# A change to a kernel

A Trainium2 kernel in Tile for eight cores. Each change is traced through the code before it is run; then its result is given, and at the end why.

## The inputs

From the reference program:

~~~python
D_MODEL = 1024
BATCH = 1
SEQ = 256
DEPTH = 1
DEC_BATCH = 1
DEC_SEQ = 1024
PAST_LEN = 128
H_RET = 4
DK_RET = 128
DV_RET = 128
RET_CHUNK = 128
H_HG = 4
DK_HG = 128
DV_HG = 128
HG_CHUNK = 64
N_EXPERTS = 16
CAPACITY_FACTOR = 2
D_EXPERT = 2048
ROPE_BASE = 10000.0
NORM_EPS = 1e-6
RET_QK = H_RET * DK_RET
RET_V = H_RET * DV_RET
HG_K = H_HG * DK_HG
HG_V = H_HG * DV_HG
COL_SIZES = [RET_QK, RET_QK, RET_V, RET_V, HG_K, HG_V, HG_K, HG_K, HG_V, D_MODEL, D_MODEL]
D_IN = int(sum(COL_SIZES))
kernel_name = "hybrid_bidir_retention_hgrn2_ec_moe"
_drawn_inputs = setup_float32
def setup_float32(seed: int = 0) -> dict:
    key = jax.random.key(0)
    ks = jax.random.split(key, 24)
    nrm = lambda k, shape, scale: jax.random.normal(k, shape, jnp.float32) * scale
    gain = lambda k, shape: 1.0 + 0.01 * jax.random.normal(k, shape, jnp.float32)
    L, D = DEPTH, D_MODEL
    return {
        "x_prompt": nrm(ks[0], (BATCH, SEQ, D), 1.0),
        "x_sample": nrm(ks[1], (DEC_BATCH, DEC_SEQ, D), 1.0),
        "c_prompt": nrm(ks[2], (BATCH, D), 1.0),
        "c_sample": nrm(ks[3], (DEC_BATCH, D), 1.0),
        "w_ada": nrm(ks[4], (L, D, 6 * D), 0.5 * D ** -0.5),
        "b_ada": nrm(ks[5], (L, 6 * D), 0.01),
        "g_pre1": gain(ks[6], (L, D)),
        "g_post1": gain(ks[7], (L, D)),
        "w_in": nrm(ks[8], (L, D, D_IN), D ** -0.5),
        "gn_ret": gain(ks[9], (L, RET_V)),
        "gn_hg": gain(ks[10], (L, HG_V)),
        "lb_logits": nrm(ks[11], (L + 1, HG_K), 0.5),
        "w_br_ret": nrm(ks[12], (L, RET_V, D), RET_V ** -0.5),
        "w_br_hg": nrm(ks[13], (L, HG_V, D), HG_V ** -0.5),
        "w_out": nrm(ks[14], (L, D, D), D ** -0.5),
        "g_pre2": gain(ks[15], (L, D)),
        "g_post2": gain(ks[16], (L, D)),
        "w_router": nrm(ks[17], (L, D, N_EXPERTS), D ** -0.5),
        "w_gate": nrm(ks[18], (L, N_EXPERTS, D, D_EXPERT), D ** -0.5),
        "w_up": nrm(ks[19], (L, N_EXPERTS, D, D_EXPERT), D ** -0.5),
        "w_down": nrm(ks[20], (L, N_EXPERTS, D_EXPERT, D), D_EXPERT ** -0.5),
    }
def setup_float32(seed=0):
    import zlib
    import numpy as np
    out = dict(_drawn_inputs(seed))
    spreads = {}
    factors = {'g_pre1': 2.843,
     'g_post1': 3.163,
     'gn_ret': 6.272,
     'gn_hg': 5.029,
     'g_pre2': 2.682,
     'g_post2': 8.0}
    for name, (base, spread) in spreads.items():
        noise = np.random.default_rng([zlib.crc32(name.encode()), seed]).standard_normal(out[name].shape)
        drawn = base * np.exp(spread * noise) if base else spread * noise
        out[name] = __import__('jax').numpy.asarray(drawn.astype(out[name].dtype))
    for name, factor in factors.items():
        out[name] = (out[name] * factor).astype(out[name].dtype)
    return out
def setup_inputs():
    return {k: jnp.asarray(v).astype(jnp.bfloat16) for k, v in setup_float32(0).items()}
~~~

## The kernel

This version passes the check below. Parts that the changes do not touch are left out, as marked.

~~~python
import numpy as np
from concourse import mybir, bass, tile
from concourse.kernels.custom_comms.mesh import tile_mesh_reducescatter_device
from concourse.kernels.custom_comms.operand import DstId, remote_transfer
from concourse.libnrt import (
    TRN2_NUM_CORES_PER_NODE,
    PhysicalAddress,
    get_dma_mask_from_physical,
    logical_to_physical_core_id,
)
F32 = mybir.dt.float32
BF = mybir.dt.bfloat16
F16 = mybir.dt.float16
I32 = mybir.dt.int32
I16 = mybir.dt.int16
A = mybir.AluOpType
AF = mybir.ActivationFunctionType
G8 = [list(range(8))]
EPS = 1e-6
NT = 1680
def input_shard_spec():
    e8 = (None, ("core_a", "core_b", "hbm"), None, None)
    return {
        "x_prompt": (None, "hbm", None),
        "x_sample": (None, "hbm", None),
        "w_gate": e8,
        "w_up": e8,
        "w_down": e8,
    }
def _tables():
    tab = np.zeros((8, 128, NT), np.float32)
    inv = 1.0 / (np.float32(10000.0) ** (np.arange(64, dtype=np.float32) / np.float32(64)))
    for pid in range(8):
# ... lines 34 to 37 left out
        T = tab[pid]
# ... lines 39 to 49 left out
        for n in range(4):
            T[:, 1665 + n] = np.exp(lg * 128 * (n if t else 3 - n))
        T[:, 1672] = np.exp(lg * (127 - i)) * sc
        T[:, 1673] = np.exp(lg * i) * sc
        T[:, 1674] = np.exp(lg * 128)
        T[:, 1675] = 1.0 if t else -1.0
        T[:, 1676] = -T[:, 1675]
    p = np.arange(128)
# ... lines 58 to 67 left out
    for g in range(8):
        R = 2 * (g % 4) + g // 4
# ... lines 70 to 85 left out
def kernel(tc, ins, outs):
# ... lines 87 to 95 left out
    V, S, PE, PO, SP = nc.vector, nc.scalar, nc.tensor, nc.gpsimd, nc.sync
    es = ExitStack()
    def ag(dst, src, pat):
        with tc.collective(replica_groups=G8, shared_outs=[dst], sems=1) as cc:
            inc = cc.remote_dma_broadcast_einops(dst, src, remote_sem=cc.sems[0], repeat=pat)
            cc.wait_inc(cc.sems[0], inc, acquire=[dst])
    def pair(dst, src):
        with tc.collective(replica_groups=G8, shared_outs=[dst], sems=2) as cc:
            passed = cc.remote_sem_update_broadcast(cc.sems[1]).ins
            for arm in tc.SwitchCoreId([mybir.EngineType.Pool], n=4 * TRN2_NUM_CORES_PER_NODE):
                _p2p(cc, arm, arm.logical ^ 1, [(src, dst, 8)])
            cc.wait_inc(cc.sems[0], 8, acquire=[dst])
            cc.wait_inc(cc.sems[1], passed.remote_sem_inc(), acquire=[dst])
    with es:
        per = es.enter_context(tc.tile_pool(name="per", bufs=1))
        ps = es.enter_context(tc.tile_pool(name="ps", bufs=1, space=bass.MemoryType.PSUM))
        w1s, mes, zes = ExitStack(), ExitStack(), ExitStack()
        w1 = w1s.enter_context(tc.tile_pool(name="w1", bufs=1, side="right"))
        wzp = zes.enter_context(tc.tile_pool(name="wzp", bufs=1, side="right"))
        fr = mes.enter_context(tc.tile_pool(name="fr", bufs=1))
        def pst(tag, bufs, shape=(128, 512), dt=F32):
            return ps.tile(list(shape), dt, name=tag, tag=tag, bufs=bufs)
        def psS(shape=(128, 512), dt=F32):
            return pst("s", 3, shape, dt)
        def psP(shape=(128, 512), dt=F32):
            return pst("p", 2, shape, dt)
        def mt(nme, shape=(128, 640), dt=F32, tag=None, bufs=1):
            return fr.tile(list(shape), dt, name=nme, tag=tag or nme, bufs=bufs)
        vr = mt("vr", (100, 128), BF)
        rows = [("c_prompt", 0, 8), ("c_sample", 8, 8), ("g_pre1", 16, 8), ("g_post1", 24, 8),
                ("g_pre2", 32, 8), ("g_post2", 40, 8), ("b_ada", 48, 48)]
        for n, (nm, r, c) in enumerate(rows):
            (SP, S)[n % 2].dma_start(out=vr[r:r + c, :], in_=ins[nm][:, :].rearrange("a (r p) -> (a r) p", p=128))
        S.dma_start(out=vr[96:97, :], in_=ins["gn_ret"][:, bass.ds(h * 128, 128)])
        SP.dma_start(out=vr[97:98, :], in_=ins["gn_hg"][:, bass.ds(h * 128, 128)])
        S.dma_start(out=vr[98:100, :], in_=ins["lb_logits"][:, bass.ds(h * 128, 128)])
        cst = per.tile([128, 514], F32, name="cst")
        PO.dma_start(out=cst[:], in_=cstd[:, :])
        IDF, ONF = cst[:, 0:128], cst[:, 128:256]
        xt = mt("xt", (128, 5, 1024), BF)
# ... lines 136 to 147 left out
        def lw(*nms):
            for nme in nms:
                SP.dma_start(out=wh[:, :, slot[nme], :], in_=wiv[:, :, bass.ds(h * 128 + gcol[nme], 128)])
        lw("ff")
        wz = wzp.tile([128, 8, 2048], BF, name="wz")
        wbr = w1.tile([128, 2, 4, 1024], BF, name="wbr")
        wo = w1.tile([128, 8, 1024], BF, name="wo")
        wr = per.tile([128, 8, 16], BF, name="wr")
        IDB = per.tile([128, 128], BF, name="IDB")
        V.tensor_copy(out=IDB[:], in_=IDF)
        IDH = per.tile([128, 128], F16, name="IDH")
        V.tensor_copy(out=IDH[:], in_=IDF)
        ONB = per.tile([128, 128], BF, name="ONB")
        V.tensor_copy(out=ONB[:], in_=ONF)
        eps = per.tile([128, 1], F32, name="eps")
# ... lines 163 to 165 left out
        vc = per.tile([128, 100], F32, name="vc")
        V.tensor_copy(out=vc[:], in_=pv[:])
# ... lines 168 to 170 left out
        V.tensor_scalar(out=cs[:], in0=cs[:], scalar1=0.5, scalar2=0.5, op0=A.mult, op1=A.add)
        V.tensor_tensor(out=cs[:], in0=cs[:], in1=vc[:, 0:16], op=A.mult)
        ch = mt("ch", (128, 8, 4), F16)
        csv = cs[:].rearrange("p (s k) -> p k s", s=2)
        V.tensor_copy(out=ch[:, :, 0:2], in_=csv)
        V.tensor_tensor(out=ch[:, :, 2:4], in0=csv, in1=ch[:, :, 0:2], op=A.subtract)
        lb = per.tile([128, 4], F32, name="lb")
        V.tensor_tensor(out=lb[:, 3:4], in0=vc[:, 98:99], in1=vc[:, 99:100], op=A.subtract)
        S.activation(out=lb[:, 0:1], in_=lb[:, 3:4], func=AF.Tanh, scale=0.5)
        V.tensor_scalar(out=lb[:, 1:2], in0=lb[:, 0:1], scalar1=-0.25, scalar2=0.25, op0=A.mult, op1=A.add)
        V.tensor_scalar(out=lb[:, 2:3], in0=lb[:, 0:1], scalar1=0.25, scalar2=-0.25, op0=A.mult, op1=A.add)
        V.tensor_scalar(out=lb[:, 3:4], in0=lb[:, 0:1], scalar1=0.25, scalar2=0.75, op0=A.mult, op1=A.add)
        FSC, NFSC, FBI = lb[:, 1:2], lb[:, 2:3], lb[:, 3:4]
        gq = per.tile([128, 2], F32, name="gq")
        V.tensor_scalar(out=gq[:], in0=vc[:, 96:98], scalar1=0.25, scalar2=None, op0=A.mult)
        mods = per.tile([128, 48, 2], F32, name="mods")
        def late_loads(pay):
            dep = pay[0:1, 0, 0:1]
            def ld(out, in_, corner):
                V.tensor_copy(out=corner, in_=dep)
                SP.dma_start(out=out, in_=in_)
            def lwd(*nms):
                for nme in nms:
                    ld(wh[:, :, slot[nme], :], wiv[:, :, bass.ds(h * 128 + gcol[nme], 128)], wh[0:1, 0, slot[nme], 0:1])
# ... lines 195 to 223 left out
        s1 = per.tile([128, 8, 2], F32, name="s1")
        b82 = lambda x: x.unsqueeze(2).to_broadcast([128, 8, 2])
        V.scalar_tensor_tensor(out=s1[:], in0=mods[:, 8:16, :], scalar=1.0, in1=b82(gpre1), op0=A.add, op1=A.mult)
        sh1 = mods[:, 0:8, :]
# ... lines 228 to 230 left out
        for j in range(5):
            if j % 2:
                V.scalar_tensor_tensor(out=jk2[:], in0=xt[:, j, :], scalar=1.0, in1=xt[:, j, :], op0=A.mult, op1=A.mult, accum_out=ss[:, j:j + 1])
            else:
                S.activation(out=jk[:], in_=xt[:, j, :], func=AF.Square, accum_out=ss[:, j:j + 1])
        def rstd_small(dst, src, scale, n):
            S.activation(out=dst, in_=src, func=AF.Sqrt, scale=scale, bias=eps[0:n, :])
            V.reciprocal(out=dst, in_=dst)
# ... lines 239 to 241 left out
        V.tensor_copy(out=rsh[:], in_=rs[:])
        rshf = mt("rshf", (128, 5))
        V.tensor_copy(out=rshf[:], in_=rsh[:])
        rsl = mt("rsl", (128, 5))
        V.tensor_tensor(out=rsl[:], in0=rs[:], in1=rshf[:], op=A.subtract)
        DG = mt("DG", (128, 5, 2, 128), F16, tag="PB")
# ... lines 248 to 262 left out
        V.tensor_copy(out=hT[:, :, 0:128], in_=h32[:])
        V.tensor_tensor(out=hl[:], in0=h32[:], in1=hT[:, :, 0:128], op=A.subtract)
        for k in range(8):
# ... lines 266 to 269 left out
            if k % 2 == 0:
                S.activation(out=hT[:, k, 128:640], in_=pq[:], func=AF.Identity, scale=s1[:, k, 1:2], bias=sh1[:, k, 1:2])
            else:
                V.tensor_scalar(out=hT[:, k, 128:640], in0=pq[:], scalar1=s1[:, k, 1:2], scalar2=sh1[:, k, 1:2], op0=A.mult, op1=A.add)
        ho = w1.tile([128, 8, 160], F16, name="ho")
        hol = w1.tile([128, 8, 32], F16, name="hol")
        V.tensor_copy(out=ho[:, :, 0:32], in_=hT[:, :, bass.ds(h * 32, 32)])
        V.tensor_copy(out=ho[:, :, 32:160], in_=hT[:, :, bass.ds(h * 128 + 128, 128)])
        V.tensor_copy(out=hol[:], in_=hl[:, :, bass.ds(h * 32, 32)])
        sz = w1.tile([128, 8, 2, 128], F16, name="sz")
        szp = w1.tile([128, 8, 2, 32], F32, name="szp")
# ... lines 281 to 293 left out
        def proj(nme):
            a, b = psS(), psP((128, 128))
            i = slot[nme]
            for k in range(8):
                w = wh[:, k, i, :]
                PE.matmul(a[:], w, hT[:, k, 128:640], start=(k == 0), stop=(k == 7))
                PE.matmul(b[:], w, hT[:, k, 0:128], start=(k == 0), stop=False)
                PE.matmul(b[:], w, hl[:, k, :], start=False, stop=(k == 7))
            return a, b
        def rot(nme, tag):
            a, b = proj(nme)
            r = mt("r" + nme, tag=tag)
            sw = mt("sw" + nme, tag="sw")
            for (o, src) in ((0, b), (128, a)):
                n = src.shape[-1]
                S.activation(out=sw[0:64, o:o + n], in_=src[64:128, :], func=AF.Copy)
                S.activation(out=sw[64:128, o:o + n], in_=src[0:64, :], func=AF.Copy)
                V.tensor_tensor(out=r[:, o:o + n], in0=src[:], in1=tab[:, o:o + n], op=A.mult)
            PO.tensor_tensor(out=sw[:], in0=sw[:], in1=tab[:, 640:1280], op=A.mult)
            V.tensor_tensor(out=r[:], in0=r[:], in1=sw[:], op=A.add)
            return r
        PP = mt("PP", (128, 2, 641))
        V.memset(PP[:, :, 0:1], 0.0)
        K1, sig, SG = {}, {}, {}
        for nme, sl in (("ff", 1), ("fb", 0)):
# ... lines 319 to 322 left out
            kx = mt("k" + nme)
            PO.tensor_scalar(out=kx[:], in0=sg[:], scalar1=NFSC, scalar2=FSC, op0=A.mult, op1=A.add)
            K1[sl], sig[sl] = kx, sg
        for nme in ("gr", "gh"):
# ... lines 327 to 340 left out
        VT = mt("VT", (128, 2, 5, 256), tag="wa")
# ... lines 342 to 344 left out
        for j in range(5):
            pn = psS((128, 256))
            for k in range(8):
                w2 = wh[:, k, 1:3, :].rearrange("p a c -> p (a c)")
                PE.matmul(pn[:], hT[:, k, j * 128:j * 128 + 128], w2, start=(k == 0), stop=(k == 7 and j > 0))
                if j == 0:
                    PE.matmul(pn[:], hl[:, k, :], w2, start=False, stop=(k == 7))
            S.activation(out=Vc[:, j, :], in_=pn[:, 0:128], func=AF.Copy, accum_out=vm[:, j:j + 1])
            V.tensor_copy(out=In[:, j, :], in_=pn[:, 128:256])
        V.tensor_scalar(out=vm[:], in0=vm[:], scalar1=1.0 / 128, scalar2=None, op0=A.mult)
        V.tensor_tensor(out=Vc[:], in0=Vc[:], in1=vm[:].unsqueeze(2).to_broadcast([128, 5, 128]), op=A.subtract)
        V.tensor_scalar(out=Vf[:, :, 0:128], in0=Vc[:], scalar1=tab[:, 1672:1673], scalar2=None, op0=A.mult)
        V.tensor_scalar(out=Vf[:, :, 128:256], in0=Vc[:], scalar1=tab[:, 1673:1674], scalar2=None, op0=A.mult)
# ... lines 358 to 361 left out
        KH, QE = {}, {}
        for sl in (1, 0):
# ... lines 364 to 369 left out
            dk = mt(f"dk{sl}")
            sgn = 1.0 if sl == 1 else -1.0
            if sl == 1:
                V.tensor_scalar(out=dk[:], in0=d[:], scalar1=-75.0, scalar2=None, op0=A.max)
                V.tensor_scalar(out=d[:], in0=d[:], scalar1=75.0, scalar2=None, op0=A.min)
            else:
                V.tensor_scalar(out=dk[:], in0=d[:], scalar1=75.0, scalar2=None, op0=A.min)
                V.tensor_scalar(out=d[:], in0=d[:], scalar1=-75.0, scalar2=None, op0=A.max)
            S.activation(out=dk[:], in_=dk[:], func=AF.Exp, scale=-sgn)
            S.activation(out=d[:], in_=d[:], func=AF.Exp, scale=sgn)
            PO.tensor_tensor(out=dk[:], in0=dk[:], in1=K1[sl][:], op=A.mult)
            KH[sl], QE[sl] = dk, d
        mid2 = PP[:, :, 32:640:64]
        V.tensor_tensor(out=e1[:], in0=mid2, in1=PP[:, :, 0:640:64], op=A.subtract)
        V.tensor_tensor(out=e2[:], in0=PP[:, :, 64:641:64], in1=mid2, op=A.subtract)
        V.tensor_tensor(out=gg[:], in0=PP[:, :, 96:640:64], in1=PP[:, :, 32:576:64], op=A.subtract)
# ... lines 386 to 392 left out
        E = mt("E", (128, 2, 4, 128))
        KN = mt("KN", (128, 5, 128))
# ... lines 395 to 405 left out
        V.tensor_copy(out=E[:, :, 0, :], in_=TB[:, 0, :].rearrange("p (a b) -> p a b", a=2))
        V.tensor_copy(out=Rf[:, 2, :], in_=TB[:, 1, 0:128])
        for j in (2, 3, 4):
            o = Rf[:, j + 1, :] if j < 4 else E[:, 0, 1, :]
            V.scalar_tensor_tensor(out=o, in0=Rf[:, j, :], scalar=gC, in1=TB[:, j, 0:128], op0=A.mult, op1=A.add)
        V.tensor_copy(out=Rb[:, 3, :], in_=TB[:, 4, 128:256])
        for j in (3, 2, 1):
            o = Rb[:, j - 1, :] if j > 1 else E[:, 1, 1, :]
            V.scalar_tensor_tensor(out=o, in0=Rb[:, j, :], scalar=gC, in1=TB[:, j, 128:256], op0=A.mult, op1=A.add)
        SS = mt("SS", (128, 2, 10, 128), tag="xt")
        kn = {}
        for sl in (1, 0):
            kn[sl] = mt(f"kn{sl}", (128, 5, 128))
            for j in range(5):
                pk = psP((128, 128))
                PE.transpose(pk[:], KH[sl][:, j * 128:j * 128 + 128], IDF)
                if j % 2:
                    V.tensor_copy(out=kn[sl][:, j, :], in_=pk[:])
                else:
                    S.activation(out=kn[sl][:, j, :], in_=pk[:], func=AF.Copy)
        TP = [psP((128, 2, 128)) for _ in range(2)]
        TS = {1: [pst("ys", 2, (128, 4, 128)) for _ in range(2)], 0: [psS((128, 4, 128)) for _ in range(2)]}
        tmat = lambda sl, c: TP[c][:, sl, :] if c < 2 else TS[sl][c % 2][:, c // 2 - 1, :]
        for c in range(10):
            r = slice(64 * (c % 2), 64 * (c % 2) + 64)
            for sl in (1, 0):
                c_ = c if sl == 1 else (1 - c if c < 2 else 11 - c)
                r = slice(64 * (c_ % 2), 64 * (c_ % 2) + 64)
                PE.matmul(tmat(sl, c_), kn[sl][r, c_ // 2, :], In[r, c_ // 2, :], start=True, stop=True)
# ... lines 435 to 437 left out
        for seg, cc_ in (("p", [0, 1]), ("s", list(range(2, 10)))):
            for n in range(len(cc_)):
                for sl in (1, 0):
                    c = cc_[n] if sl == 1 else cc_[-1 - n]
                    pk = tmat(sl, c)
                    U = mt(f"U{sl}", (128, 128), tag=f"U{sl}", bufs=2)
                    if n == 0:
                        V.tensor_copy(out=U[:], in_=pk)
                    else:
                        pc, pU = st8[sl]
                        gi = min(c, pc)
# ... lines 449 to 451 left out
                    if n == len(cc_) - 1:
                        ee = (e2 if sl == 1 else e1)[:, sl, c:c + 1]
                        V.tensor_scalar(out=E[:, 1 - sl, 2 + (seg == "s"), :], in0=U[:], scalar1=ee, scalar2=None, op0=A.mult)
        snd = mt("snd", (128, 512), tag="kn0")
        V.tensor_copy(out=snd[:], in_=E[:, bass.ds(t, 1), :, :].rearrange("p a b c -> p (a b c)"))
# ... lines 457 to 460 left out
        QBF = mt("QBF", (128, 2, 640), tag="wa")
        QC = mt("QC", tag="KN")
        t5 = lambda o: tab[:, o:o + 128].unsqueeze(1).to_broadcast([128, 5, 128])
        v5 = lambda x: x.rearrange("p (a b) -> p a b", a=5)
        V.tensor_tensor(out=v5(QBF[:, 1, :]), in0=v5(qr[:]), in1=t5(1408), op=A.mult)
        V.tensor_tensor(out=v5(QBF[:, 0, :]), in0=v5(qr[:]), in1=t5(1536), op=A.mult)
        V.tensor_tensor(out=v5(QC[:]), in0=v5(QBF[:, bass.ds(t, 1), :].rearrange("p a b -> p (a b)")),
                        in1=tab[:, 1664:1669].unsqueeze(2).to_broadcast([128, 5, 128]), op=A.mult)
        QCH = mt("QCH", tag="kn1")
        PPf = PP[:].rearrange("p a b -> p (a b)")
        rf = mt("rf", (128, 2))
        V.tensor_copy(out=rf[:, 0:1], in_=PPf[:, bass.ds(t * 513 + 128, 1)])
        V.tensor_copy(out=rf[:, 1:2], in_=PPf[:, bass.ds(t * 129 + 640, 1)])
        V.tensor_scalar(out=rf[:], in0=rf[:], scalar1=tab[:, 1676:1677], scalar2=None, op0=A.mult)
        V.tensor_copy(out=QCH[:], in_=PPf[:, bass.ds(t * 642, 640)])
# ... lines 476 to 479 left out
        V.tensor_tensor(out=QCH[:], in0=QCH[:], in1=qh[:], op=A.mult)
        PT = mt("PT", (128, 5, 128), tag="sw")
        pp = psS()
        pp0 = psP((128, 128))
        for j in range(5):
            o = pp0[:] if j == 0 else pp[:, (j - 1) * 128:j * 128]
            PE.matmul(o, kr[:, j * 128:j * 128 + 128], qr[:, j * 128:j * 128 + 128], start=True, stop=True)
        V.tensor_tensor(out=PT[:, 0, :], in0=pp0[:], in1=tab[:, 1280:1408], op=A.mult)
        V.tensor_tensor(out=PT[:, 1:5, :], in0=pp[:].rearrange("p (a b) -> p a b", a=4),
                        in1=tab[:, 1280:1408].unsqueeze(1).to_broadcast([128, 4, 128]), op=A.mult)
# ... lines 490 to 494 left out
        for sl, po in ((1, pf), (0, pb)):
            for c in range(10):
# ... lines 497 to 499 left out
                if sl == 1:
                    PE.matmul(po[b0:b0 + 64, n, 32:64], kh[:, c0:c0 + 64], qe[:, hi], start=True, stop=True)
                    PE.matmul(po[b0:b0 + 32, n, 0:32], kh[:, lo], qe[:, lo], start=True, stop=True)
                    PE.matmul(po[b0 + 32:b0 + 64, n, 0:32], kh[:, hi], zz[:], start=True, stop=True)
                else:
                    PE.matmul(po[b0:b0 + 64, n, 0:32], kh[:, c0:c0 + 64], qe[:, lo], start=True, stop=True)
                    PE.matmul(po[b0 + 32:b0 + 64, n, 32:64], kh[:, hi], qe[:, hi], start=True, stop=True)
                    PE.matmul(po[b0:b0 + 32, n, 32:64], kh[:, lo], zz[:], start=True, stop=True)
        PB = mt("PB", (128, 5, 128))
        V.memset(PB[:], 0.0)
        mb = lambda o: cst[:, o:o + 64].unsqueeze(1).to_broadcast([128, 5, 64])
        V.tensor_tensor(out=PH2[:], in0=pb[:], in1=mb(320), op=A.mult)
        for b0 in (0, 64):
# ... lines 513 to 517 left out
        yp = pst("yp", 1, (128, 256))
        yro = lambda j: yp[:, 0:128] if j == 0 else yrs[:, (j - 1) * 128:j * 128]
        yho = lambda j: yp[:, 128:256] if j == 0 else yhs[:, (j - 1) * 128:j * 128]
        for j in range(5):
            o, qs = yro(j), slice(j * 128, j * 128 + 128)
# ... lines 523 to 525 left out
            if 1 <= j <= 3:
                PE.matmul(o, Rb[:, j, :], QBF[:, 0, qs], start=False, stop=False)
            PE.matmul(o, Sin[:, 0 if j == 0 else 1, :], QC[:, qs], start=False, stop=True)
        for n in range(5):
            o = yho(n)
            PE.matmul(o, In[:, n, :], PB[:, n, :], start=True, stop=False)
            for c in (2 * n, 2 * n + 1):
# ... lines 533 to 536 left out
                if c not in (1, 9):
                    PE.matmul(oc, SS[:, 0, c, :], QE[0][:, qs], start=False, stop=False)
            PE.matmul(o, Sin[:, 2 if n == 0 else 3, :], QCH[:, n * 128:n * 128 + 128], start=False, stop=True)
        yb = mt("yb", (128, 8, 384), F16, tag="wh")
        PO.memset(yb[:], 0.0)
        ybv = yb[:].rearrange("p (h t) f -> p t h f", t=2)[:, bass.ds(t, 1), :, :].rearrange("p a h f -> p (a h) f")
        RT = mt("RT", (128, 10))
# ... lines 544 to 553 left out
            V.scalar_tensor_tensor(out=sg[:, 0:128], in0=sg[:, 0:128], scalar=gq[:, m:m + 1], in1=yp[:, po:po + 128], op0=A.mult, op1=A.mult)
            V.scalar_tensor_tensor(out=sg[:, 128:640], in0=sg[:, 128:640], scalar=gq[:, m:m + 1], in1=ys[:], op0=A.mult, op1=A.mult)
        for m, nme in enumerate(("gr", "gh")):
            pr = psS()
            pr0 = psP((128, 128))
            for j in range(5):
                o = pr0[:] if j == 0 else pr[:, (j - 1) * 128:j * 128]
                PE.matmul(o, RT[:, 5 * m + j:5 * m + j + 1].to_broadcast([128, 128]), IDF, start=True, stop=True)
            sg = SG[nme]
            h4 = lambda x: x.rearrange("p (h f) -> p h f", h=4)
            V.tensor_tensor(out=sg[:, 0:128], in0=sg[:, 0:128], in1=pr0[:], op=A.mult)
            yhi = mt(f"yhi{m}", (128, 128), F16)
            V.tensor_copy(out=yhi[:], in_=sg[:, 0:128])
            V.tensor_copy(out=ybv[:, :, m * 160:m * 160 + 32], in_=h4(yhi[:]))
            V.tensor_tensor(out=ybv[:, :, 320 + m * 32:352 + m * 32], in0=h4(sg[:, 0:128]), in1=h4(yhi[:]), op=A.subtract)
            V.tensor_tensor(out=ybv[:, :, m * 160 + 32:m * 160 + 160], in0=h4(sg[:, 128:640]), in1=h4(pr[:]), op=A.mult)
        zes.close()
        yrp = w1s.enter_context(tc.tile_pool(name="yrp", bufs=1, side="right"))
        yr = yrp.tile([128, 8, 384], F16, name="yr")
        with tc.collective(replica_groups=G8, shared_outs=[yr[:]], sems=1) as cc:
            inc = cc.remote_dma_broadcast_einops(yr[:], yb[:], remote_sem=cc.sems[0], rearrange="R p S f -> S p R f")
            cc.wait_inc(cc.sems[0], inc, acquire=[yr[:]])
        mes.close()
        ma = es.enter_context(tc.tile_pool(name="ma", bufs=1))
        x1n = ma.tile([128, 2, 1024], F32, name="x1n")
        gp2n = ma.tile([128, 2, 1024], F16, name="gp2n")
        chunks = {}
        def load_chunk(pool, tag, e, kind, q, dep=None):
            tl = pool.tile([128, 4096], BF, name=f"{kind}{e}{q}", tag=tag, bufs=1)
            if dep is not None:
                V.tensor_copy(out=tl[0:1, 0:1], in_=dep)
            if kind == "d":
                v = tl[:].rearrange("p (k c) -> p k c", k=4)
                src = ins["w_down"][0, e].rearrange("(k p) c -> p k c", p=128)[:, q * 4:q * 4 + 4, :]
            else:
                v = tl[:].rearrange("p (k c) -> p k c", k=8)
                src = ins["w_gate" if kind == "g" else "w_up"][0, e].rearrange("(k p) c -> p k c", p=128)[:, :, q * 512:q * 512 + 512]
            SP.dma_start(out=v, in_=src)
            chunks[(e, kind, q)] = v
        rp = es.enter_context(tc.tile_pool(name="rp", bufs=1))
        bes = ExitStack()
        bp = bes.enter_context(tc.tile_pool(name="bp", bufs=1, side="right"))
        xo = bp.tile([128, 2, 1024], BF, name="xo")
        S.dma_start(out=xo[:, 0, :], in_=ins["x_sample"][0, bass.ds(h * 128, 128), :])
        S.dma_start(out=xo[0:32, 1, :], in_=ins["x_prompt"][0, bass.ds(h * 32, 32), :])
        x1 = bp.tile([128, 8, 160], F32, name="x1")
        pxs = psP((128, 8, 128), BF)
        pxp = psP((128, 8, 32), BF)
        for k in range(8):
            PE.transpose(pxs[:, k, :], xo[:, 0, k * 128:k * 128 + 128], IDB[:])
            PE.transpose(pxp[:, k, :], xo[0:32, 1, k * 128:k * 128 + 128], IDB[0:32, 0:32])
        V.tensor_copy(out=x1[:, :, 32:160], in_=pxs[:])
        V.tensor_copy(out=x1[:, :, 0:32], in_=pxp[:])
        gp1 = bp.tile([128, 8, 2], F32, name="gp1")
        V.tensor_tensor(out=gp1[:], in0=mods[:, 16:24, :], in1=b82(gpost1), op=A.mult)
        s2 = bp.tile([128, 8, 2], F32, name="s2")
        V.scalar_tensor_tensor(out=s2[:], in0=mods[:, 32:40, :], scalar=1.0, in1=b82(gpre2), op0=A.add, op1=A.mult)
        gv = bp.tile([128, 3, 8, 2], F16, name="gv")
        V.tensor_tensor(out=gv[:, 0], in0=mods[:, 40:48, :], in1=b82(gpost2), op=A.mult)
        V.tensor_copy(out=gv[:, 1], in_=mods[:, 24:32, :])
        V.tensor_tensor(out=gv[:, 2], in0=mods[:, 24:32, :], in1=gv[:, 1], op=A.subtract)
        sh2n = bp.tile([128, 2, 1024], F16, name="sh2n")
        for i, dst in ((0, gp2n), (1, sh2n)):
            for s_ in range(2):
                for k2 in range(2):
                    px = psS()
                    for k4 in range(4):
                        PE.matmul(px[:, k4 * 128:k4 * 128 + 128], gv[:, i, k2 * 4 + k4, s_:s_ + 1].to_broadcast([128, 128]), IDH[:], start=True, stop=True)
                    S.activation(out=dst[:, 1 - s_, k2 * 512:k2 * 512 + 512], in_=px[:], func=AF.Copy)
        shw = bp.tile([128, 2, 16], F32, name="shw")
        for s_ in range(2):
            px = psP((128, 16))
            for k in range(8):
                for i in (1, 2):
                    PE.matmul(px[:], gv[:, i, k, s_:s_ + 1].to_broadcast([128, 128]), wr[:, k, :], start=(k == 0 and i == 1), stop=(k == 7 and i == 2))
            V.tensor_copy(out=shw[:, s_, :], in_=px[:])
        yo = bp.tile([128, 4, 384], F16, name="yo")
        V.tensor_copy(out=yo[:], in_=yr[:].rearrange("p (h t) f -> p t h f", t=2)[:, bass.ds(t, 1), :, :].rearrange("p a h f -> p (a h) f"))
        for q in range(4):
            load_chunk(ma, f"c{2 * q}", 0, "g", q, yo[0:1, 0, 0:1])
            load_chunk(ma, f"c{2 * q + 1}", 0, "u", q, yo[0:1, 0, 0:1])
        mg = bp.tile([128, 8, 160], F16, name="mg")
        mgl = bp.tile([128, 8, 32], F16, name="mgl")
        mp = bp.tile([128, 8, 32], F32, name="mp")
        for m in range(8):
            pbk = psS((128, 2, 160))
            for br in range(2):
                for k in range(4):
                    w = wbr[:, br, k, m * 128:m * 128 + 128]
                    if k == 3:
                        PE.matmul(pbk[:, br, 0:32], w, yo[:, k, 320 + br * 32:352 + br * 32], start=False, stop=False)
                    PE.matmul(pbk[:, br, :], w, yo[:, k, br * 160:br * 160 + 160], start=(k == 0), stop=(k == 3))
                    if k < 3:
                        PE.matmul(pbk[:, br, 0:32], w, yo[:, k, 320 + br * 32:352 + br * 32], start=False, stop=False)
            gm = bp.tile([128, 2, 160], F32, name="gm", tag="gm", bufs=2)
            V.scalar_tensor_tensor(out=gm[:, :, 32:160], in0=sz[:, m], scalar=1.0, in1=pbk[:, :, 32:160], op0=A.add, op1=A.mult)
            V.scalar_tensor_tensor(out=gm[:, :, 0:32], in0=szp[:, m], scalar=1.0, in1=pbk[:, :, 0:32], op0=A.add, op1=A.mult)
            V.tensor_tensor(out=mg[:, m, :], in0=gm[:, 0, :], in1=gm[:, 1, :], op=A.add)
            V.tensor_tensor(out=mp[:, m, :], in0=gm[:, 0, 0:32], in1=gm[:, 1, 0:32], op=A.add)
            V.tensor_tensor(out=mgl[:, m, :], in0=mp[:, m, :], in1=mg[:, m, 0:32], op=A.subtract)
        zs = bp.tile([128, 8, 160], F32, name="zs")
        sq = bp.tile([128, 8, 160], BF, name="sq")
        pms = psP((128, 160))
        SEG = ((0, slice(0, 32)), (1, slice(32, 160)))
        for m in range(8):
            pz = psS((128, 160))
            for k in range(8):
                w = wo[:, k, m * 128:m * 128 + 128]
                if k == 7:
                    PE.matmul(pz[:, 0:32], w, mgl[:, k, :], start=False, stop=False)
                PE.matmul(pz[:], w, mg[:, k, :], start=(k == 0), stop=(k == 7))
                if k < 7:
                    PE.matmul(pz[:, 0:32], w, mgl[:, k, :], start=False, stop=False)
            S.activation(out=sq[:, m, :], in_=pz[:], func=AF.Square)
            for s_, c_ in SEG:
                V.tensor_scalar(out=zs[:, m, c_], in0=pz[:, c_], scalar1=gp1[:, m, s_:s_ + 1], scalar2=None, op0=A.mult)
            if m > 0:
                PE.matmul(pms[:], ONB[:], sq[:, m - 1, :], start=(m == 1), stop=False)
        PE.matmul(pms[:], ONB[:], sq[:, 7, :], start=False, stop=True)
        r1 = bp.tile([128, 160], F32, name="r1")
        S.activation(out=r1[:], in_=pms[:], func=AF.Sqrt, scale=1.0 / 1024, bias=eps[:])
        V.reciprocal(out=r1[:], in_=r1[:])
        x1h = bp.tile([128, 8, 160], F16, name="x1h")
        x1l = bp.tile([128, 8, 160], F16, name="x1l")
        pss, psp = psP((128, 1)), psP((32, 1))
        for k4 in range(4):
            kk = slice(2 * k4, 2 * k4 + 2)
            V.tensor_tensor(out=zs[:, kk, :], in0=zs[:, kk, :], in1=r1[:].unsqueeze(1).to_broadcast([128, 2, 160]), op=A.mult)
            V.tensor_tensor(out=x1[:, kk, :], in0=x1[:, kk, :], in1=zs[:, kk, :], op=A.add)
            S.activation(out=sq[:, kk, :], in_=x1[:, kk, :], func=AF.Square)
            for s_, c_ in SEG:
                n = c_.stop - c_.start
                V.tensor_tensor(out=zs[:, kk, c_], in0=x1[:, kk, c_], in1=s2[:, kk, s_:s_ + 1].to_broadcast([128, 2, n]), op=A.mult)
            S.activation(out=x1h[:, kk, :], in_=zs[:, kk, :], func=AF.Copy)
            V.tensor_tensor(out=x1l[:, kk, :], in0=zs[:, kk, :], in1=x1h[:, kk, :], op=A.subtract)
        af = per.tile([128, 2, 16], F32, name="af")
        V.memset(af[:], 0.0)
        h2n = bp.tile([128, 2, 1056], I16, name="h2n")
        sm = bp.tile([128, 2, 4], F32, name="sm")
        for i, (s_, c_) in enumerate(SEG[::-1]):
            n = c_.stop - c_.start
            pss = psP((128, 17))
            for k in range(8):
                PE.matmul(pss[0:n, 0:1], sq[:, k, c_], ONB[:, 0:1], start=(k == 0), stop=(k == 7))
            for k in range(8):
                PE.matmul(pss[0:n, 1:17], x1h[:, k, c_], wr[:, k, :], start=(k == 0), stop=False)
                PE.matmul(pss[0:n, 1:17], x1l[:, k, c_], wr[:, k, :], start=False, stop=(k == 7))
            r2, mxl, sme = (sm[0:n, i, q:q + 1] for q in range(3))
            S.activation(out=r2, in_=pss[0:n, 0:1], func=AF.Sqrt, scale=1.0 / 1024, bias=eps[0:n, :])
            V.reciprocal(out=r2, in_=r2)
            lg = bp.tile([128, 16], F32, name=f"lg{i}")
            V.scalar_tensor_tensor(out=lg[0:n, :], in0=pss[0:n, 1:17], scalar=r2, in1=shw[0:n, s_, :], op0=A.mult, op1=A.add)
            V.tensor_reduce(out=mxl, in_=lg[0:n, :], axis=mybir.AxisListType.X, op=A.max)
            V.tensor_scalar(out=mxl, in0=mxl, scalar1=-1.0, scalar2=None, op0=A.mult)
            S.activation(out=af[0:n, i, :], in_=lg[0:n, :], func=AF.Exp, bias=mxl, accum_out=sme)
            V.reciprocal(out=sme, in_=sme)
            V.tensor_scalar(out=af[0:n, i, :], in0=af[0:n, i, :], scalar1=sme, scalar2=None, op0=A.mult)
        afa = per.tile([128, 8, 32], F32, name="afa")
        ag(afa[:], af[:].rearrange("p a b -> p (a b)"), "R p f -> S p R f")
        hall = nc.dram_tensor("hall", [1024, 1056], I16)
        halp = nc.dram_tensor("halp", [256, 1056], I16)
# ... lines 715 to 725 left out
        ams = rp.tile([128, 8, 2], F32, name="ams")
        amp = rp.tile([128, 2, 2], F32, name="amp")
# ... lines 728 to 732 left out
        rid = rp.tile([128, 1280], F16, name="rid")
        S.dma_start(out=rid[:], in_=ridd[:, :].to_broadcast([128, 1280]))
        IOT, IOT32 = cst[:, 512:513], cst[:, 513:514]
        TRI = cst[:, 384:512]
        PTs = [rp.tile([128, 1024], BF, name=f"PTs{j}") for j in range(2)]
        PTp = rp.tile([64, 256], BF, name="PTp")
        idx = rp.tile([128, 2, 3], F32, name="idx")
        idi = rp.tile([128, 2, 2], I32, name="idi")
        gat = rp.tile([128, 2, 2], F32, name="gat")
        xe = []
        def rank(j):
            row = rp.tile([128, 1280], F32, name="row", tag="row", bufs=1)
# ... lines 745 to 755 left out
            def cmps(N, g, aj, o, outs_):
                cmp = rp.tile([128, 1024], BF, name="cmp", tag="cmp", bufs=2)
                eqt = rp.tile([128, 128], BF, name="eqt", tag="eqt", bufs=2)
# ... lines 759 to 776 left out
            jkk = rp.tile([128, 512], F32, name="jkk", tag="jkk", bufs=1)
            V.scalar_tensor_tensor(out=jkk[0:32, 0:256], in0=rkp[0:32, :], scalar=IOT[0:32, :], in1=rid[0:32, 1024:1280], op0=A.is_equal, op1=A.mult, accum_out=idx[0:32, j, 2:3])
            V.tensor_copy(out=idi[0:32, j, 1:2], in_=idx[0:32, j, 2:3])
            for g in range(8):
                yield from cmps(1024, g, ams[:, g, j:j + 1], 0, [rk0, rk1])
            yield
            for q, rk in ((0, rk0), (1, rk1)):
                V.scalar_tensor_tensor(out=jkk[:], in0=rk[:], scalar=IOT, in1=rid[:, q * 512:q * 512 + 512], op0=A.is_equal, op1=A.mult, accum_out=idx[:, j, q:q + 1])
            V.tensor_tensor(out=idi[:, j, 0:1], in0=idx[:, j, 0:1], in1=idx[:, j, 1:2], op=A.add)
            yield
            xg = rp.tile([128, 1056], I16, name=f"xg{j}", tag="xg", bufs=1)
            xgp = rp.tile([32, 1056], I16, name=f"xgp{j}", tag="xgp", bufs=1)
            PO.indirect_dma_start(xgp[:], None, halp[:, :], bass.IndirectOffsetOnAxis(ap=idi[0:32, j, 1:2], axis=0))
            PO.indirect_dma_start(xg[:], None, hall[:, :], bass.IndirectOffsetOnAxis(ap=idi[:, j, 0:1], axis=0))
            V.tensor_scalar(out=PTs[j][:, 0:512], in0=rk0[:], scalar1=IOT, scalar2=None, op0=A.is_equal)
            V.tensor_scalar(out=PTs[j][:, 512:1024], in0=rk1[:], scalar1=IOT, scalar2=None, op0=A.is_equal)
            V.tensor_scalar(out=PTp[pj, :], in0=rkp[pj, :], scalar1=IOT32[pj, :], scalar2=None, op0=A.is_equal)
            yield "gathered"
            px = psS((128, 8, 128), BF)
            pq = psP((128, 8, 32), BF)
            for k in range(8):
                PE.transpose(pq[:, k, :], xgp[:, k * 128:k * 128 + 128].bitcast(BF), IDB[0:32, 0:32])
            for k in range(8):
                PE.transpose(px[:, k, :], xg[:, k * 128:k * 128 + 128].bitcast(BF), IDB[:])
            xe_ = rp.tile([128, 8, 160], BF, name=f"xe{j}")
            V.tensor_copy(out=xe_[:, :, 128:160], in_=pq[:])
            V.tensor_copy(out=xe_[:, :, 0:128], in_=px[:])
            V.tensor_copy(out=gat[:, j, 0:1], in_=xg[:, 1024:1056].bitcast(F32)[:, bass.ds(pid * 2 + j, 1)])
            V.tensor_copy(out=gat[pj, j, 1:2], in_=xgp[:, 1024:1056].bitcast(F32)[:, bass.ds(pid * 2 + j, 1)])
            xe.append(xe_)
            xgs.append(xg)
        xgs = []
        for _ in rank(0):
            pass
        xg0 = xgs[0]
        for k2 in range(2):
            px, pq = psP(), psP()
            for k4 in range(4):
                k = k2 * 4 + k4
                PE.transpose(px[:, k4 * 128:k4 * 128 + 128], x1[:, k, 32:160], IDF)
                PE.transpose(pq[0:32, k4 * 128:k4 * 128 + 128], x1[:, k, 0:32], IDF)
            S.activation(out=x1n[:, 0, k2 * 512:k2 * 512 + 512], in_=px[:], func=AF.Copy)
            S.activation(out=x1n[0:32, 1, k2 * 512:k2 * 512 + 512], in_=pq[0:32, :], func=AF.Copy)
        bes.close()
        w1s.close()
        mo = es.enter_context(tc.tile_pool(name="mo", bufs=1, side="right"))
        for q in range(4):
            load_chunk(mo, f"r{q}", 0, "d", q, xg0[0:1, 0:1].bitcast(BF))
        for q in range(2):
            load_chunk(mo, f"r{4 + 2 * q}", 1, "g", q, xg0[0:1, 0:1].bitcast(BF))
            load_chunk(mo, f"r{5 + 2 * q}", 1, "u", q, xg0[0:1, 0:1].bitcast(BF))
        for q in range(2, 4):
            load_chunk(ma, f"c{2 * q - 4}", 1, "g", q)
            load_chunk(ma, f"c{2 * q - 3}", 1, "u", q)
        for q in range(4):
            load_chunk(ma, f"c{4 + q}", 1, "d", q)
        es.enter_context(tc.manual_schedule())
        yes = [mo.tile([128, 1024], BF, name=f"yes{j}") for j in range(2)]
        yep = mo.tile([64, 1024], BF, name="yep")
        act = mo.tile([128, 16, 160], BF, name="act")
        yT = mo.tile([128, 8, 160], BF, name="yT")
        CH = ((0, 512), (512, 256), (768, 256))
        tl8 = lambda nm, i, dh, n=128: mo.tile([n, 8, CH[dh][1]], BF, name=nm, tag=f"r{4 * (dh % 2) + i}", bufs=1)
        fin = {}
        def combine(dh):
            d0, dn = CH[dh]
            ds_ = slice(d0, d0 + dn)
            snds, sndp = tl8(f"snds{dh}", 0, dh), tl8(f"sndp{dh}", 1, dh, 32)
            rcvs, rcvp = tl8(f"rcvs{dh}", 2, dh), tl8(f"rcvp{dh}", 3, dh, 32)
            nb = 512 // dn
            for q in range(2 // nb):
                pc = psS((128, nb, dn))
                for b in range(nb):
                    tt = q * nb + b
                    PE.matmul(pc[:, b, :], PTp[:, tt * 128:tt * 128 + 128], yep[:, ds_], start=True, stop=True)
                for hh in range(4):
                    o, i_ = sndp[:, 2 * hh + q:2 * hh + q + nb, :], pc[32 * hh:32 * hh + 32]
                    if hh % 2:
                        V.tensor_copy(out=o, in_=i_)
                    else:
                        S.activation(out=o, in_=i_, func=AF.Copy)
            for q in range(8 // nb):
                pc = psS((128, nb, dn))
                for b in range(nb):
                    R = q * nb + b
                    g = (R % 2) * 4 + R // 2
                    for j in range(2):
                        PE.matmul(pc[:, b, :], PTs[j][:, g * 128:g * 128 + 128], yes[j][:, ds_], start=(j == 0), stop=(j == 1))
                o = snds[:, q * nb:q * nb + nb, :]
                if q % 2:
                    V.tensor_copy(out=o, in_=pc[:])
                else:
                    S.activation(out=o, in_=pc[:], func=AF.Copy)
            with tc.collective(replica_groups=G8, shared_outs=[rcvs[:], rcvp[:]], sems=1) as cc:
                inc = cc.remote_dma_broadcast_einops(rcvs[:], snds[:], remote_sem=cc.sems[0], rearrange="R p S f -> S p R f")
                inc += cc.remote_dma_broadcast_einops(rcvp[:], sndp[:], remote_sem=cc.sems[0], rearrange="R p S f -> S p R f")
                cc.wait_inc(cc.sems[0], inc, acquire=[rcvs[:], rcvp[:]])
            fin[dh] = (rcvs, rcvp)
        r3 = mo.tile([128, 2, 4], F32, name="rms3")
        jf = mo.tile([128, 2, 1024], F32, name="jf")
        jq = mo.tile([128, 512], BF, name="jq")
        def total(dh):
            d0, dn = CH[dh]
            ds_ = slice(d0, d0 + dn)
            for i, (rc, n) in enumerate(zip(fin[dh], (128, 32))):
                pt = pst("ys", 2, (128, dn))
                for r in range(8):
                    PE.matmul(pt[0:n, :], IDB[0:n, 0:n], rc[:, r, :], start=(r == 0), stop=(r == 7))
                S.activation(out=jq[0:n, 0:dn], in_=pt[0:n, :], func=AF.Square, accum_out=r3[0:n, i, dh:dh + 1])
                V.tensor_tensor(out=jf[0:n, i, ds_], in0=pt[0:n, :], in1=gp2n[0:n, i, ds_], op=A.mult)
        rk1g, gathered = rank(1), False
        for j in range(2):
            if j == 1:
                for _ in rk1g:
                    pass
            for f in range(16):
                if j == 0 and not gathered:
                    gathered = next(rk1g) == "gathered"
                pa = psS((128, 2, 160))
                q, c0 = f // 4, (f % 4) * 128
                for kind, i in (("g", 0), ("u", 1)):
                    for k in range(8):
                        PE.matmul(pa[:, i, :], chunks[(j, kind, q)][:, k, c0:c0 + 128], xe[j][:, k, :], start=(k == 0), stop=(k == 7))
                sl_ = mo.tile([128, 160], F32, name="sl", tag="sl", bufs=2)
                S.activation(out=sl_[:], in_=pa[:, 0, :], func=AF.Silu)
                V.tensor_tensor(out=act[:, f, :], in0=sl_[:], in1=pa[:, 1, :], op=A.mult)
            if j == 0:
                while not gathered:
                    gathered = next(rk1g) == "gathered"
            pj = slice(32 * j, 32 * j + 32)
            for dh, (d0, dn) in enumerate(CH):
                nm = dn // 128
                for m in range(d0 // 128, d0 // 128 + nm):
                    pd = psS((128, 160))
                    for f in range(16):
                        PE.matmul(pd[:], chunks[(j, "d", f // 4)][:, f % 4, m * 128:m * 128 + 128], act[:, f, :], start=(f == 0), stop=(f == 15))
                    S.activation(out=yT[:, m, :], in_=pd[:], func=AF.Copy)
                ds_ = slice(d0, d0 + dn)
                pt = psP((128, dn), BF)
                pt2 = psP((64, dn), BF)
                for m in range(nm):
                    PE.transpose(pt[:, m * 128:m * 128 + 128], yT[:, d0 // 128 + m, 0:128], IDB[:])
                    PE.transpose(pt2[pj, m * 128:m * 128 + 128], yT[:, d0 // 128 + m, 128:160], IDB[:])
                V.tensor_scalar(out=yes[j][:, ds_], in0=pt[:], scalar1=gat[:, j, 0:1], scalar2=None, op0=A.mult)
                V.tensor_scalar(out=yep[pj, ds_], in0=pt2[pj, :], scalar1=gat[pj, j, 1:2], scalar2=None, op0=A.mult)
                if j == 1:
                    if dh == 0:
                        S.activation(out=r3[0:1, 0, 3:4], in_=eps[0:1, :], func=AF.Sqrt)
                    if dh == 2:
                        total(0)
                    combine(dh)
        total(1)
        total(2)
        fo = [mo.tile([128, 2, 512], BF, name=f"fo{a}") for a in range(2)]
        fs = [ma.tile([128, 8, 512], BF, name=f"fs{a}", tag=f"c{a}", bufs=1) for a in range(2)]
        fp = [ma.tile([32, 8, 512], BF, name=f"fp{a}", tag=f"c{2 + a}", bufs=1) for a in range(2)]
        for x in fs + fp:
            PO.memset(x[:], 0.0)
        rr = r3[:, :, 3]
        for i, n in ((0, 128), (1, 32)):
            V.tensor_tensor(out=rr[0:n, i:i + 1], in0=r3[0:n, i, 0:1], in1=r3[0:n, i, 1:2], op=A.add)
            V.tensor_tensor(out=rr[0:n, i:i + 1], in0=rr[0:n, i:i + 1], in1=r3[0:n, i, 2:3], op=A.add)
            rstd_small(rr[0:n, i:i + 1], rr[0:n, i:i + 1], 1.0 / 1024, n)
        with tc.collective(replica_groups=G8, shared_outs=[x[:] for x in fs + fp], sems=2) as cc:
            for a in range(2):
                ds_ = slice(a * 512, a * 512 + 512)
                for i, n in ((0, 128), (1, 32)):
                    V.scalar_tensor_tensor(out=fo[a][0:n, i, :], in0=jf[0:n, i, ds_], scalar=rr[0:n, i:i + 1], in1=x1n[0:n, i, ds_], op0=A.mult, op1=A.add)
                for arm in tc.SwitchCoreId([mybir.EngineType.Pool], n=4 * TRN2_NUM_CORES_PER_NODE):
                    rk = arm.logical % 8
                    _p2p(cc, arm, arm.logical - rk, [(fo[a][:, 0, :], fs[a][:, rk, :], 6),
                                                     (fo[a][0:32, 1, :], fp[a][:, rk, :], 2)], a)
                    if rk == 0 and a == 1:
                        for b in range(2):
                            cc.wait_inc(cc.sems[b], 64, acquire=[fs[b][:], fp[b][:]])
        for a in range(2):
            ds_ = slice(a * 512, a * 512 + 512)
            for tt in range(2):
                SP.dma_start(out=outs[1][0, tt * 512:tt * 512 + 512, ds_].rearrange("(h p) d -> p h d", p=128), in_=fs[a][:, tt:8:2, :])
                S.dma_start(out=outs[0][0, tt * 128:tt * 128 + 128, ds_].rearrange("(h p) d -> p h d", p=32), in_=fp[a][:, tt:8:2, :])
~~~

## The check

Each version is built for the chip and then run in the instruction-level simulator with its race detector on. The run must end, and the outputs must be finite and agree with the reference within bounds. A version can fail by a data race, a semaphore race, a deadlock, NaN or inf, wrong values, a read of memory that it has not written, or a refusal by the build. The simulator fills memory that was never written with NaN and refuses most reads of bytes that still belong to an earlier tile. Tile gives a tile its slot at its first write; tiles of one tag take their slots in the order in which the code first writes them, while other ready work may be reordered; a deadlock over slots is found when the kernel is built.

## Change 1, to the kernel above

~~~diff
--- before.py
+++ after.py
@@ -592,7 +592,7 @@
             chunks[(e, kind, q)] = v
         rp = es.enter_context(tc.tile_pool(name="rp", bufs=1))
         bes = ExitStack()
-        bp = bes.enter_context(tc.tile_pool(name="bp", bufs=1, side="right"))
+        bp = bes.enter_context(tc.tile_pool(name="bp", bufs=1))
         xo = bp.tile([128, 2, 1024], BF, name="xo")
         S.dma_start(out=xo[:, 0, :], in_=ins["x_sample"][0, bass.ds(h * 128, 128), :])
         S.dma_start(out=xo[0:32, 1, :], in_=ins["x_prompt"][0, bass.ds(h * 32, 32), :])
@@ -670,6 +670,10 @@
             if m > 0:
                 PE.matmul(pms[:], ONB[:], sq[:, m - 1, :], start=(m == 1), stop=False)
         PE.matmul(pms[:], ONB[:], sq[:, 7, :], start=False, stop=True)
+        w1s.close()
+        r2p = es.enter_context(tc.tile_pool(name="r2p", bufs=1, side="right"))
+        for q in range(4):
+            load_chunk(r2p, f"r{q}", 0, "d", q)
         r1 = bp.tile([128, 160], F32, name="r1")
         S.activation(out=r1[:], in_=pms[:], func=AF.Sqrt, scale=1.0 / 1024, bias=eps[:])
         V.reciprocal(out=r1[:], in_=r1[:])
@@ -818,13 +822,11 @@
             S.activation(out=x1n[:, 0, k2 * 512:k2 * 512 + 512], in_=px[:], func=AF.Copy)
             S.activation(out=x1n[0:32, 1, k2 * 512:k2 * 512 + 512], in_=pq[0:32, :], func=AF.Copy)
         bes.close()
-        w1s.close()
-        mo = es.enter_context(tc.tile_pool(name="mo", bufs=1, side="right"))
-        for q in range(4):
-            load_chunk(mo, f"r{q}", 0, "d", q, xg0[0:1, 0:1].bitcast(BF))
+        mo = es.enter_context(tc.tile_pool(name="mo", bufs=1))
         for q in range(2):
-            load_chunk(mo, f"r{4 + 2 * q}", 1, "g", q, xg0[0:1, 0:1].bitcast(BF))
-            load_chunk(mo, f"r{5 + 2 * q}", 1, "u", q, xg0[0:1, 0:1].bitcast(BF))
+            pl = (r2p, mo)[q]
+            load_chunk(pl, f"r{4 + 2 * q}", 1, "g", q, xg0[0:1, 0:1].bitcast(BF))
+            load_chunk(pl, f"r{5 + 2 * q}", 1, "u", q, xg0[0:1, 0:1].bitcast(BF))
         for q in range(2, 4):
             load_chunk(ma, f"c{2 * q - 4}", 1, "g", q)
             load_chunk(ma, f"c{2 * q - 3}", 1, "u", q)
@@ -836,7 +838,7 @@
         act = mo.tile([128, 16, 160], BF, name="act")
         yT = mo.tile([128, 8, 160], BF, name="yT")
         CH = ((0, 512), (512, 256), (768, 256))
-        tl8 = lambda nm, i, dh, n=128: mo.tile([n, 8, CH[dh][1]], BF, name=nm, tag=f"r{4 * (dh % 2) + i}", bufs=1)
+        tl8 = lambda nm, i, dh, n=128: (mo if dh % 2 and i > 1 else r2p).tile([n, 8, CH[dh][1]], BF, name=nm, tag=f"r{4 * (dh % 2) + i}", bufs=1)
         fin = {}
         def combine(dh):
             d0, dn = CH[dh]
@@ -903,6 +905,11 @@
             if j == 0:
                 while not gathered:
                     gathered = next(rk1g) == "gathered"
+            else:
+                fs = [ma.tile([128, 8, 512], BF, name=f"fs{a}", tag=f"c{a}", bufs=1) for a in range(2)]
+                fp = [ma.tile([32, 8, 512], BF, name=f"fp{a}", tag=f"c{2 + a}", bufs=1) for a in range(2)]
+                for x in fs + fp:
+                    V.memset(x[:], 0.0)
             pj = slice(32 * j, 32 * j + 32)
             for dh, (d0, dn) in enumerate(CH):
                 nm = dn // 128
@@ -928,10 +935,6 @@
         total(1)
         total(2)
         fo = [mo.tile([128, 2, 512], BF, name=f"fo{a}") for a in range(2)]
-        fs = [ma.tile([128, 8, 512], BF, name=f"fs{a}", tag=f"c{a}", bufs=1) for a in range(2)]
-        fp = [ma.tile([32, 8, 512], BF, name=f"fp{a}", tag=f"c{2 + a}", bufs=1) for a in range(2)]
-        for x in fs + fp:
-            PO.memset(x[:], 0.0)
         rr = r3[:, :, 3]
         for i, n in ((0, 128), (1, 32)):
             V.tensor_tensor(out=rr[0:n, i:i + 1], in0=r3[0:n, i, 0:1], in1=r3[0:n, i, 1:2], op=A.add)
~~~

### Trace

1. The hunks in order.
 - `bp` loses `side="right"` and now sits on the left, above `per`, `ma` and `rp`.
 - After the last `pms` matmul, `w1s.close()` is moved up, a right-side pool `r2p` opens, and four `load_chunk(r2p, f"r{q}", 0, "d", q)` run without `dep`.
 - After `bes.close()`, `mo` opens on the left. Expert 1's g/u chunks go to `r2p` for q=0 (tags r4, r5) and to `mo` for q=1 (r6, r7).
 - `tl8` picks `mo` for odd `dh` with i>1, otherwise `r2p`.
 - `fs`/`fp` (tags c0..c3 of `ma`) and their memsets move into the `else` of `if j == 0`, on VectorE instead of GpSimd. The later copy is removed.
 - No PSUM tag or semaphore changes.

2. Pool nesting. The left stack is `per`, (`fr`, closed by `mes.close()`), `ma`, `rp`, `bp`. `bes.close()` removes `bp` from the top, then `mo` opens there. The right stack is `w1`, (`wzp`, closed by `zes.close()`), `yrp`. `w1s.close()` removes `yrp` and `w1`, then `r2p` opens on an empty right side.
 Can `rp` still take tiles (`row`, `xe1`) after a pool opened above it? `ma` already takes c0..c7 after `rp` opened over it, and `per.tile(... name="af")` comes with `ma`, `rp` above. Late growth under another pool is therefore used by the printed code already.

3. What of `w1` is read after the early close? Printed tiles: `wbr` and `sz`/`szp` are last read in the `pbk` loop; `wo` in `PE.matmul(pz[:], w, mg[:, k, :]...)`, m=7 being the last trip; `yr` in the copy to `yo`; `ho`, `hol` belong to the earlier projections. All of these stand before the close. After it the printed lines read `pms`, `zs`, `x1`, `s2`, `sq`, `wr`, `shw`, `eps`, which live in PSUM, `bp` or `per`. Lines 715 to 725 are left out; nothing printed suggests a `w1` tile there, and they are not guessed at.

4. Space while `bp` and `r2p` coexist, in bytes per partition.
 - `r2p`: r0..r5, 6 × 8192 = 49152. The `w1` side it replaces: 16384 + 16384 + 2560 + 512 + 4096 + 2048 + 6144 (`yr`) = 48128 printed. Growth is at most 1024.
 - `bp`: xo 4096, x1 5120, gp1/s2/gv 224, sh2n 4096, shw 128, yo 3072, mg 2560, mgl 512, mp 1024, gm 2560, zs 5120, sq 2560, r1 640, x1h and x1l 5120, h2n 4224, sm and lg 160: 41216.
 - `ma`: 8192 + 4096 + 65536 = 77824.
 - `rp`, printed tiles: about 28480. `per`, printed: about 5216.
 - Sum: 5216 + 77824 + 28480 + 41216 + 49152 = 201888, against about 208 KiB = 212992 usable, as the Trainium skill gives for SBUF. About 11100 remain for tiles in left-out lines, and the earlier layout already carried the same hidden tiles with at most 1024 less.

5. Space with `mo`. Its tiles: r6, r7 16384; yes 4096; yep 2048; act 5120; yT 2560; rms3 32; jf 8192; jq 1024; sl 1280; fo 4096; total 44832. With `r2p` that is 93984, exactly what the single earlier `mo` held. The total does not change; only the split between sides does.

6. Tags against pools. Does any tag have its loader in one pool and its successor in the other?
 - dh=0: `4*(0)+i` gives r0..r3, all `r2p`, after (0,d,0..3).
 - dh=1: r4, r5 with i=0,1 go to `r2p`, after (1,g,0) and (1,u,0). i=2,3 give r6, r7 in `mo`, after (1,g,1) and (1,u,1), since `pl = (r2p, mo)[q]`.
 - dh=2: `2 % 2` is 0, so r0..r3 in `r2p`, after the dh=0 tiles.
 Sizes: 8×512×2 = 8192 for dh=0, 4096 for the others, never above the slot. Every pair agrees.

7. Slot cycles. `rcvs2` (r2) needs `rcvs0` released; `total(0)` is called before `combine(2)` in `if dh == 2`. `snds0` (r0) needs (0,d,0) released; its last reader is the j=0 down projection, ahead of `combine(0)`, which runs only at j=1. dh=1 needs the g/u chunks of q=0,1, last read at f=7 of j=1. No later instruction is needed to free an earlier slot.

8. The loads without `dep`. The removed V copy from `xg0` was the first write of each d tile; the DMA is now the first write.
 Could it overwrite `wo` while PE still reads? The bytes belong to closed `w1` tiles, and Tile makes the release depend on all accessors, so SP's DMA waits for the last `pz` matmul and the `yr` read. Those waits concern PE and VectorE work whose inputs (`mg`, `sq`, `yo`) need no later SP transfer, so SP cannot block its own condition. Readers at j=0 use `chunks[(0,"d",f//4)]`, the same keys, filled by the full DMA. The copy's value itself was only a placeholder overwritten by the chunk.

9. `bp` now overlays old `fr` bytes, possibly `yb`, the source of the `yr` broadcast. Is an `xo` load able to overwrite `yb` during the send? `ma` and `rp` were already placed over `fr`, and `snds2` reuses `snds0`'s slot after a broadcast of the same form; the source is an access that the release covers. The new `bp` reuse has the same kind of dependency. `xo` may start later, which changes time only.

10. `mo` over old `bp`. r6 is first written by `V.tensor_copy(out=corner...)`-style code in `load_chunk`: `V.tensor_copy(out=tl[0:1, 0:1], in_=dep)`, with `dep` from `xg0` in `rp`, still open. Readers of `bp` such as the `x1` transposes into `px`, `pq` precede `bes.close()`, and the release waits for them. `xg1` uses the same one-buffer tag as `xg0`, but it is written inside `rk1g`, after these four `dep` copies in the code.

11. The early `fs`/`fp`. Order per tag: c0 holds (0,g,0), then (1,g,2), then `fs0`; c1 (1,u,2), then `fs1`; c2 (1,g,3), then `fp0`; c3 (1,u,3), then `fp1`. Trips at j=1: f=0 reads r4/r5, f=8 reads c0/c1, f=15 reads c2/c3, the last use. The `else` stands after the f loop, so all readers are issued before the memsets. The d chunks of expert 1 sit in c4..c7 and are untouched while the down projection follows.
 Does waiting on PE there stall VectorE for good? VectorE has already waited for f=15's `pa` for the `act` product, so the wait needs nothing beyond finished PE work.

12. Legality and remote writes. `V.memset` on bf16 SBUF tiles of 128 and 32 partitions from partition 0 is within VectorE's reach. The zeroing must precede any peer's write into core 0's `fs`. The collective still names `shared_outs=[x[:] for x in fs + fp]` and comes after the memsets in the code; the tiles are now written earlier and on another engine, both tracked. `_p2p` is left out, yet its arguments are unchanged. Names `fs`, `fp` are bound at j=1, the last trip, before their use, and the loop variable `x` is not read elsewhere.

13. Weighing. Tags, slot order, lifetimes and names all agree. The riskiest access is the undelayed DMA of (0,d,q) into bytes of `wo`/`wbr`; it is closed by `w1s.close()` standing after the last `pz` read and by the release waits. The remaining doubt is the `bp`+`r2p` sum with left-out tiles, where about 11 KB is free on printed figures. The forecast is a pass; if not, a refusal over space would come first.

Verdict before the run: it passes the check (chance of passing: 86 in 100).

### Result

The version passed the check.

## Why change 1 passed

A near version read memory that it had not written, or went out of bounds:

~~~text
concourse.bass_interp.WorkerFailure: Worker process crashed during simulation: 3 (exit code 1), 4 (exit code 1), 5 (exit code 1), 7 (exit code 1), 8 (exit code 1)
Worker 3 raised RuntimeError: Attempt to read data for sbuf tensor fs0_4130 (id: 284) accessed memory that's potentially conflicting with
- g12_2782 (line 582, id: 197)
(The other workers' errors are in this exception's `raised`, and on stderr.)
~~~

From that version to this one:

~~~diff
--- before.py
+++ after.py
@@ -906,4 +906,9 @@
                 while not gathered:
                     gathered = next(rk1g) == "gathered"
+            else:
+                fs = [ma.tile([128, 8, 512], BF, name=f"fs{a}", tag=f"c{a}", bufs=1) for a in range(2)]
+                fp = [ma.tile([32, 8, 512], BF, name=f"fp{a}", tag=f"c{2 + a}", bufs=1) for a in range(2)]
+                for x in fs + fp:
+                    V.memset(x[:], 0.0)
             pj = slice(32 * j, 32 * j + 32)
             for dh, (d0, dn) in enumerate(CH):
@@ -931,6 +936,4 @@
         total(2)
         fo = [mo.tile([128, 2, 512], BF, name=f"fo{a}") for a in range(2)]
-        fs = [ma.tile([128, 8, 512], BF, name=f"fs{a}", tag=f"c{a}", bufs=1) for a in range(2)]
-        fp = [ma.tile([32, 8, 512], BF, name=f"fp{a}", tag=f"c{2 + a}", bufs=1) for a in range(2)]
         rr = r3[:, :, 3]
         for i, n in ((0, 128), (1, 32)):
~~~

The place that the near version broke is the zeroing of `fs` and `fp`, which this version does in `else:`. They take tags c0 to c3, whose earlier holders are expert 1's chunks: `g12` is gate chunk (1, "g", 2) in c0.

By the printed arguments, `_p2p` sends to `arm.logical - rk`, and only the `rk == 0` arm announces arrivals into `fs` and `fp`. Yet the closing `SP.dma_start(...in_=fs[a][:, tt:8:2, :])` and its `fp` twin stand outside any arm, so every core reads the tiles. On the other cores the one printed local write is `V.memset(x[:], 0.0)`.

The near version created the tiles but had no memset at all. Its message shows it: a read of `fs0` met memory of `g12`, since by the printed code nothing writes `fs0` on a core whose `rk` is not 0, and the bytes still belonged to the chunk. The section on the check states that a tile gets its slot at its first write, and that the simulator refuses most reads of an earlier tile's bytes; the message applies that rule.

This version restores the memset, after the f loop whose f=15 trip is the last reader of c2 and c3 (c0 and c1 end at f=11) and before the collective. The other moves hold: `wo`, `wbr` and `yr` have their last printed reads before `w1s.close()`, and each r tag stays in one pool.

On a chip. No chip run of this version is shown, and a pass in the simulator leaves that open.

The trace in hindsight. The forecast was right. Step 11 decided the slot order and step 6 the pool of each tag; both recount correctly, as do the byte sums of steps 4 and 5 (201888 and 44832). Step 12 covered the memset as something that "must precede any peer's write into core 0's `fs`". It did not say that on the remaining cores the memset is the only printed write before the output DMA, which the near run exposes. Step 13 ranked the undelayed d loads and space above this. Step 4 rested on left-out tiles and step 12 on the unseen `_p2p`; the pass settles the space doubt for this build.

To carry over. When the zeroing of a receive buffer is moved, and only one core receives while all cores run the closing read, check that every core still writes the whole tile after the slot's last reader and before that read.
